# A change to a kernel

A Trainium2 kernel in raw Bass. Each change is traced through the code before it is run; then its result is given, and at the end why.

## The inputs

From the reference program:

~~~python
D_MODEL = 1024
BATCH = 1
SEQ = 512
DEPTH = 1
DEC_BATCH = 8
DEC_SEQ = 1
PAST_LEN = 512
PAGE_SIZE = 128
SB_HEADS = 8
SB_HEAD_DIM = 64
SB_BLOCK = 128
SB_BIAS_INIT = -7.0
GDN_HEADS = 8
GDN_K_DIM = 64
GDN_V_DIM = 64
GDN_CONV = 4
GDN_CHUNK = 64
N_MEM = 256
MEM_HEADS = 4
MEM_HEAD_DIM = 128
N_EXPERTS = 64
TOP_K = 8
N_GROUPS = 8
TOPK_GROUPS = 4
D_EXPERT = 256
D_SHARED = 256
ROUTE_SCALE = 2.5
MOE_BLOCK = 64
DN_ALPHA = (2 * DEPTH) ** 0.25
DN_BETA = (8 * DEPTH) ** -0.25
LN_EPS = 1e-5
RMS_EPS = 1e-6
L2_EPS = 1e-6
SB_W = SB_HEADS * SB_HEAD_DIM
GDN_QK_W = GDN_HEADS * GDN_K_DIM
GDN_V_W = GDN_HEADS * GDN_V_DIM
GDN_CONV_W = 2 * GDN_QK_W + GDN_V_W
MEM_W = MEM_HEADS * MEM_HEAD_DIM
N_BRANCH = 3
IN_SPLITS = (SB_W, SB_W, SB_W, GDN_CONV_W, GDN_V_W, GDN_HEADS, GDN_HEADS, MEM_W, N_BRANCH * D_MODEL)
D_IN = sum(IN_SPLITS)
kernel_name = 'hybrid_sb_gdn_mem_moe_decode_step'
~~~

The reference program's inputs, by name, type and shape:

~~~text
x_prompt: float32 [1, 512, 1024]
x_sample: float32 [8, 1, 1024]
cache_sb_k: float32 [40, 128, 8, 64]
cache_sb_v: float32 [40, 128, 8, 64]
page_table: int32 [8, 4]
state_gdn: float32 [8, 8, 64, 64]
state_gdn_conv: float32 [8, 3, 1536]
cache_mem_k: float32 [8, 256, 4, 128]
cache_mem_v: float32 [8, 256, 4, 128]
mem_prompt: float32 [1, 256, 1024]
w_in: float32 [1024, 7184]
sb_logit_bias: float32 [8]
conv_w: float32 [4, 1536]
gdn_A_log: float32 [8]
gdn_dt_bias: float32 [8]
gdn_norm_w: float32 [64]
w_mem_k: float32 [1024, 512]
w_mem_v: float32 [1024, 512]
w_br_sb: float32 [512, 1024]
w_br_gdn: float32 [512, 1024]
w_br_mem: float32 [512, 1024]
w_o: float32 [1024, 1024]
ln1_g: float32 [1024]
ln1_b: float32 [1024]
w_router: float32 [1024, 64]
router_bias: float32 [64]
w_exp_gate: float32 [64, 1024, 256]
w_exp_up: float32 [64, 1024, 256]
w_exp_down: float32 [64, 256, 1024]
w_sh_gate: float32 [1024, 256]
w_sh_up: float32 [1024, 256]
w_sh_down: float32 [256, 1024]
ln2_g: float32 [1024]
ln2_b: float32 [1024]
~~~

## The kernel

This version passes the check below. Parts that the changes do not touch are left out, as marked.

~~~python
import numpy as np
from contextlib import ExitStack
import concourse.bass as bass
import concourse.mybir as mybir
F32 = mybir.dt.float32
I32 = mybir.dt.int32
ALU = mybir.AluOpType
ACT = mybir.ActivationFunctionType
AX = mybir.AxisListType
P = 128
D = 1024
KC = D // P
SEQ = 512
NB = 8
T = SEQ + NB
TH = T // 2
NT = SEQ // P
H = 8
HD = 64
MH = 4
NM = 256
# ... lines 22 to 33 left out
NE = 64
NG = 8
DE = 256
# ... lines 37 to 42 stand in the diff
NW = 4
ALPHA = 2.0 ** 0.25
LN_EPS = 1e-5
# ... lines 46 to 52 left out
        self.eng, self.sem, self.n, self.off = eng, sem, 0, 0
# ... lines 54 to 62 left out
def tok_tiles():
    return [(t * P, P) for t in range(NT)] + [(SEQ, NB)]
def exp_ln_table(nc):
    nc.scalar.preload_act_table_set("natural_log_exp_and_others")
def phase_load(nc, g, x):
    s_const, s_zero, s_bones, s_tp, s_cp = (g.sem(n) for n in
# ... lines 69 to 71 left out
    with ExitStack() as ctx:
        xt = ctx.enter_context(nc.sbuf_tensor("x_rows", [P, NT + 1, D], F32))
        mt = ctx.enter_context(nc.sbuf_tensor("mem_rows", [P, 2, D], F32))
        rows = [(xt[:, t, :], P) for t in range(NT)] + [(xt[0:NB, NT, :], NB)] + [(mt[:, m, :], P) for m in range(2)]
# ... lines 76 to 78 left out
        block = ctx.enter_context(nc.Block())
# ... lines 80 to 93 left out
        def _(pool):
# ... lines 95 to 101 left out
            pool.affine_select(out=g.ident[:, :], in_=g.ident[:, :], compare_op=ALU.not_equal, fill=1.0,
                               base=0, pattern=[[-1, P]], channel_multiplier=1).then_inc(s_const, 1)
            pool.affine_select(out=g.UT[:, :], in_=g.UT[:, :], compare_op=ALU.is_ge, fill=0.0,
                               base=0, pattern=[[1, P]], channel_multiplier=-1).then_inc(s_const, 1)
            pool.affine_select(out=g.UTs[:, :], in_=g.UTs[:, :], compare_op=ALU.is_gt, fill=0.0,
                               base=0, pattern=[[1, P]], channel_multiplier=-1).then_inc(s_const, 1)
            pool.affine_select(out=g.TRI[:, :], in_=g.TRI[:, :], compare_op=ALU.is_ge, fill=0.0,
                               base=0, pattern=[[-1, P]], channel_multiplier=1).then_inc(s_const, 1)
            for n in range(7):
# ... lines 111 to 115 left out
                pool.affine_select(out=v, in_=v, compare_op=ALU.is_ge, fill=0.0, base=0,
                                   pattern=[[-2 * s, nb], [0, s]], channel_multiplier=1).then_inc(s_zero, 1)
                pool.wait_ge(s_zero, 13 + 3 * n)
# ... lines 119 to 125 stand in the diff
            for n, (src, m) in enumerate(rows):
                pe.wait_ge(land[n], 16)
                if n >= 2:
# ... lines 129 to 144 left out
def phase_proj(nc, g, x):
# ... lines 146 to 153 left out
    s_w = [g.sem(f"in_w{i}_loaded") for i in range(2)]
    s_kv = [g.sem(f"in_kv{i}_loaded") for i in range(4)]
    wv = x["w_in"].rearrange("(p k) n -> p k n", k=KC)
    flat = lambda v: v.rearrange("p a b c -> p (a b c)")
    def kv_total(m):
        return sum(16 * (PG if (i // NB) % 2 == 0 else 1) for i in range(m % 4, m + 1, 4))
    with ExitStack() as ctx:
        sb = lambda n, sh, d=F32: ctx.enter_context(nc.sbuf_tensor("in_" + n, sh, d))
        W = [sb(f"w{i}", [P, KC, 256]) for i in range(2)]
        KV = [g.OT[:, 4 * i:4 * i + 4, 0:SEQ] for i in range(3)] + [g.VT[:, :, :]]
        prod = g.MKV
        tab = sb("table", [1, NB * PG], I32)
# ... lines 166 to 170 left out
        block = ctx.enter_context(nc.Block())
        @block.sync
        def _(sp):
# ... lines 174 to 176 left out
            def cached(m):
                kind, b, dst = m // NB, m % NB, KV[m % 4]
# ... lines 179 to 205 left out
        def _(pool):
# ... lines 207 to 209 left out
            for j in range(4):
                pool.affine_select(out=mask_sb[:, :], in_=mask_sb[:, :], compare_op=ALU.not_equal, fill=1.0, base=-40 * j,
                                   pattern=[[-1, H], [0, HD]], channel_multiplier=1).then_inc(s["fills"], 1)
                pool.affine_select(out=mask_mem[:, :], in_=mask_mem[:, :], compare_op=ALU.not_equal, fill=1.0, base=-36 * j,
                                   pattern=[[-1, MH], [0, P]], channel_multiplier=1).then_inc(s["fills"], 1)
                pool.wait_ge(s["fills"], 3 + 2 * (j + 1))
            pool.sem_inc(s["masks_ready"], 1)
        @block.tensor
        def _(pe):
            def rows(j):
# ... lines 220 to 260 left out
            def mem_turn():
                pe.wait_ge(s["mem_scores"], 1)
                for m in range(2):
                    ins = nc.tensor.transpose(g.PS[0:NB * MH, 5, m * P:(m + 1) * P], sd[:, m, :, :].rearrange("p b h -> p (b h)"), g.ident[:, :])
                ins.then_inc(s["mem_t"], 1)
            def mem_turn_back():
                pe.wait_ge(s["mem_p"], 1)
# ... lines 268 to 274 stand in the diff
                if n >= 2:
                    pe.wait_ge(s["chunk_copied"], n - 1)
                c = n % 2
# ... lines 278 to 304 left out
        def _(act):
            link = Link(act, s["alink"])
            exp_ln_table(nc)
            for n in range(NCK):
# ... lines 309 to 320 left out
                if n == 18:
                    act.wait_ge(s["mem_max"], 1)
                    nc.scalar.activation(pm[:, :], g.PS[0:32, 5, 0:NM], ACT.Exp, bias=st1[:, 0:1], scale=SC,
                                         accum_out=st2[:, 0:1]).then_inc(s["mem_exp"], 1)
# ... lines 325 to 402 left out
        block = ctx.enter_context(nc.Block())
# ... lines 404 to 465 left out
        block = ctx.enter_context(nc.Block())
# ... lines 467 to 509 left out
        block = ctx.enter_context(nc.Block())
# ... lines 511 to 619 left out
        block = ctx.enter_context(nc.Block())
# ... lines 621 to 681 left out
        self.nc, self.g, self.first, self.count, self.bank = nc, g, first, count, bank
# ... lines 683 to 722 left out
        sb = lambda n, s: ctx.enter_context(nc.sbuf_tensor(n, s, F32))
# ... lines 724 to 729 left out
        block = ctx.enter_context(nc.Block())
# ... lines 731 to 845 left out
def phase_gdn(nc, g, y):
# ... lines 847 to 854 left out
    with ExitStack() as ctx:
        sb = lambda n, sh: ctx.enter_context(nc.sbuf_tensor("gdn_" + n, sh, F32))
        E, MT, QK, X, XT, Y = (sb(n, [P, H, P]) for n in ("E", "MT", "QK", "X", "XT", "Y"))
        MS = [sb(f"MS{i}", [P, H, P]) for i in range(2)]
        KE, KTL, VN, O = (sb(n, [P, SBW]) for n in ("KE", "KTL", "VN", "O"))
        NW = sb("NW", [P, 4, P])
# ... lines 861 to 865 left out
        quarter = lambda b: g.PS[:, b, 0:4 * HD].rearrange("p (c e) -> p c e", e=HD)
        OS, VP = (lambda o: quarter(4 if o else 7)), (lambda o: quarter(5 if o else 6))
        block = ctx.enter_context(nc.Block())
# ... lines 869 to 1060 left out
def phase_sample(nc, g, x, y):
# ... lines 1062 to 1065 left out
    BH = NB * H
    with ExitStack() as ctx:
        sb = lambda n, sh, d=F32: ctx.enter_context(nc.sbuf_tensor("smp_" + n, sh, d))
# ... lines 1069 to 1076 left out
        rows, gt = sb("rows", [BH, 4, HD]), sb("gt", [BH, 2])
# ... lines 1078 to 1080 left out
        block = ctx.enter_context(nc.Block())
# ... lines 1082 to 1216 left out
        block = ctx.enter_context(nc.Block())
# ... lines 1218 to 1263 left out
        ins = nc.vector.bn_stats(stats[0:m, h, :], src[:, h * 512:(h + 1) * 512])
# ... lines 1265 to 1267 left out
    link(nc.vector.scalar_tensor_tensor(out=dst, in0=src, scalar=agg[0:m, 0:1], in1=gain[0:m, :], op0=ALU.subtract, op1=ALU.mult))
    return nc.vector.scalar_tensor_tensor(out=dst, in0=dst, scalar=rstd[0:m, 0:1], in1=shift[0:m, :], op0=ALU.mult, op1=ALU.add)
def phase_out(nc, g, x):
# ... lines 1271 to 1274 left out
    tiles = tok_tiles()
    with ExitStack() as ctx:
        sb = lambda n, sh: ctx.enter_context(nc.sbuf_tensor("out_" + n, sh, F32))
        W, xr = g.BW, sb("x", [P, 2, D])
        gain, shift, stats, agg, rstd = sb("gain", [P, D]), sb("shift", [P, D]), sb("stats", [P, 2, 6]), sb("agg", [P, 2]), sb("rstd", [P, 1])
        block = ctx.enter_context(nc.Block())
# ... lines 1281 to 1294 left out
        def _(pe):
# ... lines 1296 to 1306 left out
            def transposes(t):
                t0, m = tiles[t]
# ... lines 1309 to 1322 left out
        def _(act):
            link = Link(act, s_al)
            def copy_ht(t):
                t0, m = tiles[t]
                act.wait_ge(s_tp, t + 1)
                src = g.PS[:, 4 + 2 * (t % 2):6 + 2 * (t % 2), :].rearrange("p b (k m) -> p (b k) m", m=P)[:, :, 0:m]
                nc.scalar.activation(g.XT[:, :, t0:t0 + m], src, ACT.Copy).then_inc(s_cp, 1)
# ... lines 1330 to 1351 left out
def expert_gate_up(sp, x, dst, e, sem):
    for j, w in enumerate((x["w_exp_gate"], x["w_exp_up"])):
        sp.dma_start(dst[:, j, :, :], w[e].rearrange("o (p k) f -> p (o k) f", k=KC)).then_inc(sem, 16)
# ... lines 1355 to 1364 stand in the diff
        sb = lambda n, sh, d=F32: ctx.enter_context(nc.sbuf_tensor("rt_" + n, sh, d))
# ... lines 1366 to 1385 stand in the diff
        def _(sp):
            sp.dma_start(wr[:, :, :], x["w_router"].rearrange("(p k) n -> p k n", k=KC)).then_inc(s["w_loaded"], 16)
# ... lines 1388 to 1400 stand in the diff
            for t, (t0, m) in enumerate(tiles):
                for k in range(KC):
                    ins = nc.tensor.matmul(g.PS[0:m, 0, t * NE:(t + 1) * NE], g.XT[:, k, t0:t0 + m], wr[:, k, :],
                                           start=k == 0, stop=k == KC - 1)
            ins.then_inc(s["logits_done"], 1)
            def gate_up(t):
                t0, m = tiles[t]
# ... lines 1408 to 1411 left out
                ins.then_inc(s["gu_done"], 1)
            def down(t):
                t0, m = tiles[t]
                pe.wait_ge(s["sh_ready"], t + 1)
                for j in range(2):
                    ins = nc.tensor.transpose(g.PS[:, 5, j * P:j * P + m], sg[0:m, t, j::2], g.ident[0:m, 0:m])
                ins.then_inc(s["ht_done"], 1)
                pe.wait_ge(s["ht_copied"], t + 1)
                if t >= 1:
                    pe.wait_ge(s["y_copied"], t)
                for h in range(2):
# ... lines 1423 to 1453 stand in the diff
            act.wait_ge(s["init"], 1)
            nc.scalar.activation(SC[:, 0:4, :], g.PS[:, 0, 0:4 * NE].rearrange("p (t e) -> p t e", e=NE), ACT.Sigmoid).then_inc(s["scores_ready"], 1)
            nc.scalar.activation(SC[0:NB, 4, :], g.PS[0:NB, 0, 4 * NE:5 * NE], ACT.Sigmoid).then_inc(s["scores_ready"], 1)
            for t, (t0, m) in enumerate(tiles):
                act.wait_ge(s["gu_done"], t + 1)
                nc.scalar.activation(sg[0:m, t, :], g.PS[0:m, 3 + t % 2, 0:DE], ACT.Silu).then_inc(s["sg_ready"], 1)
                nc.scalar.activation(su[0:m, t, :], g.PS[0:m, 3 + t % 2, DE:2 * DE], ACT.Copy).then_inc(s["su_ready"], 1)
            for t, (t0, m) in enumerate(tiles):
                act.wait_ge(s["ht_done"], t + 1)
                nc.scalar.activation(sht[:, :, 0:m], g.PS[:, 5, 0:2 * P].rearrange("p (j m) -> p j m", j=2)[:, :, 0:m], ACT.Copy).then_inc(s["ht_copied"], 1)
                act.wait_ge(s["y_done"], t + 1)
                nc.scalar.activation(g.ACC[0:m, t, :], g.PS[0:m, 6:8, :].rearrange("p b n -> p (b n)"), ACT.Copy).then_inc(s["y_copied"], 1)
        @block.gpsimd
# ... lines 1467 to 1491 stand in the diff
            link(V.tensor_tensor(BI[:, :, :], SC[:, :, :], g.rb_bc[:, :].unsqueeze(1).to_broadcast([P, 5, NE]), ALU.add))
            for t in range(5):
                for q in range(NG):
                    ins = V.max(M8[:, t, q, :], BI[:, t, q * 8:(q + 1) * 8])
# ... lines 1496 to 1506 stand in the diff
            link(V.tensor_tensor(e8(BI[:, :, :]), e8(BI[:, :, :]), g8(cnt[:, :, :]), ALU.mult))
            link(V.tensor_scalar(cnt[:, :, :], cnt[:, :, :], BIG, -BIG, ALU.mult, ALU.add))
            link(V.tensor_tensor(e8(BI[:, :, :]), e8(BI[:, :, :]), g8(cnt[:, :, :]), ALU.add))
            for t in range(5):
                ins = V.max(m8[:, t, :], BI[:, t, :])
            link(ins)
            for t in range(5):
                ins = V.match_replace(T1[:, t, :], m8[:, t, :], BI[:, t, :], -3.0 * BIG)
# ... lines 1515 to 1582 stand in the diff
        block = ctx.enter_context(nc.Block())
        h_quarters = g.h_dram.rearrange("t (a c) -> (t a) c", a=4)
        rows_of = lambda b: g.PS[0:CAP, 5:7, :] if b else g.PS[0:CAP, 0:2, :]
        gate0, up0 = (lambda b: g.PS[0:CAP, 2 + b, 0:P]), (lambda b: g.PS[0:CAP, 2 + b, P:2 * P])
# ... lines 1587 to 1589 left out
        def _(sp):
            sp.dma_start(hrow, g.h_dram[0:SEQ, :].rearrange("(t p) d -> p t d", p=P)).then_inc(s["residual_rows"], 16)
            sp.dma_start(hsmp[:, :], g.h_dram[SEQ:T, :]).then_inc(s["residual_rows"], 16)
            with sp.Fori(0, BODY) as i:
                for b in range(NW):
                    sp.wait_ge(s["gu_done"], i * NW + b + 1)
                    expert_gate_up(sp, x, WG[b], bass.ds(i * NW + NW + b, 1), s_gu[b])
                    sp.wait_ge(s["y_done"], i * NW + b + 1)
                    expert_down(sp, x, WD[b], bass.ds(i * NW + NW + b, 1), s_d[b])
            total = sp.value_load(g.over[0:1, NE:NE + 1], min_val=0, max_val=NOV)
            sp.wait_ge(s["y_done"], NE)
            sp.sem_inc(s["o_y"], 1)
# ... lines 1602 to 1609 left out
        def _(pool):
            def indices(dst, src, count):
                pool.tensor_copy(dst, src).then_inc(s["icol"], 1)
                pool.wait_ge(s["icol"], count)
                pool.sem_inc(s["icol_seen"], 1)
            def gather(u, sem):
                for q in range(XG):
                    pool.indirect_dma_start(out=xg[u][:, q, :], out_offset=None, in_=h_quarters,
                                            in_offset=bass.IndirectOffsetOnAxis(ap=gcol[u][:, q:q + 1], axis=0),
                                            bounds_check=4 * T - 1, oob_is_err=False).then_inc(sem, 16)
            def scatter(b, sem):
                pool.indirect_dma_start(out=g.y_dram, out_offset=bass.IndirectOffsetOnAxis(ap=scol[b][0:CAP, :], axis=0),
                                        in_=yy[b][:, :], in_offset=None,
                                        bounds_check=T * TOPK - 1, oob_is_err=False).then_inc(sem, 16)
            gidx = lambda u, c: (gcol[u][:, :], g.gslots[:, :, c].rearrange("p q o -> p (q o)"))
            sidx = lambda b, c: (scol[b][0:CAP, :], g.slots[0:CAP, c])
            col = lambda i, u: bass.ds(i * NW + u, 1) if not isinstance(i, int) else slice(i * NW + u, i * NW + u + 1)
            def step(i, u, last=False):
                if not last:
                    pool.wait_ge(s["xt_copied"], i * NW + u + 2)
                    indices(*gidx((u + 1) % NW, col(i, NW + u + 1)), i * 2 * NW + NW + 2 * u + 2)
                    gather((u + 1) % NW, s_x[(u + 1) % NW])
                if not isinstance(i, int) or i * NW + u >= 2:
                    pool.wait_ge(s_y[u % 2], i * 16 * NW // 2 + 16 * (u // 2))
                indices(*sidx(u % 2, col(i, u)), i * 2 * NW + NW + 2 * u + 3 if not last else (i + 1) * NW + NE - NW + u + 1)
# ... lines 1635 to 1644 stand in the diff
            for u in range(NW):
                step(0, u)
            with pool.Fori(1, BODY - 1) as i:
                for u in range(NW):
                    step(i, u)
            for u in range(2 * NW):
                step(BODY - 1, u, last=u >= NW - 1)
            for b in range(2):
# ... lines 1653 to 1663 stand in the diff
                        pool.wait_ge(s["o_stored"], i * 16 + 16)
                        pool.sem_inc(s["o_free"], 1)
        @block.tensor
        def _(pe):
            def gate_up_products(b, w):
                for k in range(KC):
                    for j, (row_major, col_major) in enumerate(((gate0(b), gate1(b)), (up0(b), up1(b)))):
                        first, last = k == 0 and j == 0, k == KC - 1 and j == 1
# ... lines 1672 to 1684 left out
            def gate_up(i, u):
                pe.wait_ge(s_gu[u % NW], i * 32 + 32 * (u // NW + 1))
                pe.wait_ge(s["xt_copied"], i * NW + u + 1)
                pe.wait_ge(s["h_ready"], i * NW + u + 1)
                gate_up_products(u % 2, u % NW).then_inc(s["gu_done"], 1)
            def h_t(i, u):
                pe.wait_ge(s["h_ready"], i * NW + u + 3)
                h_transpose(u % 2).then_inc(s["ht_done"], 1)
            def down(i, u):
                pe.wait_ge(s_d[u % NW], i * 16 + 16 * (u // NW + 1))
                pe.wait_ge(s["ht_copied"], i * NW + u + 1)
                if not isinstance(i, int) or i * NW + u >= 2:
                    pe.wait_ge(s["y_copied"], i * NW + u - 1)
                down_products(u % 2, u % NW).then_inc(s["y_done"], 1)
# ... lines 1699 to 1727 left out
        def _(act):
# ... lines 1729 to 1757 left out
            for b in range(2):
                act.wait_ge(s_y[b], 16 * NE // 2)
# ... lines 1760 to 1768 left out
        def _(dve):
# ... lines 1770 to 1776 left out
            def rows_t(i, u):
                dve.wait_ge(s_x[u % NW], i * 16 * XG + 16 * XG * (u // NW + 1))
                if not isinstance(i, int) or i * NW + u >= 2:
                    dve.wait_ge(s["gu_done"], i * NW + u - 1)
                transpose_rows(u % 2, u % NW).then_inc(s["xt_copied"], 1)
            def gated(i, u):
                dve.wait_ge(s["silu_ready"], i * NW + u + 1)
                if not isinstance(i, int) or i * NW + u >= 2:
                    dve.wait_ge(s["y_done"], i * NW + u - 1)
                gate(u % 2).then_inc(s["h_ready"], 1)
            def ht_copy(i, u):
                dve.wait_ge(s["ht_done"], i * NW + u + 1)
                copy_ht(u % 2).then_inc(s["ht_copied"], 1)
            def step(i, u):
# ... lines 1791 to 1798 stand in the diff
            gated(0, 0)
            def residual(t, src):
                m = tok_tiles()[t][1]
# ... lines 1802 to 1821 left out
            with dve.If(total > 0):
                with dve.Fori(0, NOV) as i:
                    with dve.If(total > i):
                        dve.wait_ge(s["o_gathered"], i * 16 * XG + 16 * XG)
# ... lines 1826 to 1830 left out
def phase_final(nc, g, x, y):
# ... lines 1832 to 1841 left out
    tiles = [(p, t, *tok_tiles()[t]) for p, t in enumerate((0, NT, 1, 2, 3))]
    with ExitStack() as ctx:
        sb = lambda n, sh: ctx.enter_context(nc.sbuf_tensor("fin_" + n, sh, F32))
# ... lines 1845 to 1848 left out
        block = ctx.enter_context(nc.Block())
# ... lines 1850 to 1910 left out
        def _(dve):
# ... lines 1912 to 1915 left out
            nc.vector.tensor_copy(swt[:, :], g.PS[0:NB * TOPK, 6, 0:NB]).then_inc(s_wtc, 1)
# ... lines 1917 to 1936 left out
def build(nc, x, y, stop=99):
    g = Shared()
    phase_sems = []
    def sem(name):
        phase_sems.append(nc.alloc_semaphore(name=name))
        return phase_sems[-1]
    def end_phase():
        nc.clear_and_free_semaphores(phase_sems)
        nc.all_engine_barrier(sem_only=True)
        phase_sems.clear()
# ... lines 1947 to 1953 stand in the diff
        g.PS = ctx.enter_context(nc.psum_tensor("PS", [P, 8, 512], F32))
        g.ident, g.UT, g.UTs, g.TRI, g.ones, g.nones, g.bones = (
            sb(n, [P, P]) for n in ("ident", "UT", "UTs", "TRI", "ones", "nones", "bones"))
        g.LM = sb("LM", [P, 7, P])
        g.one_c, g.eps_l2, g.eps_ln = (sb(n, [P, 1])[:, :] for n in ("one_c", "eps_l2", "eps_ln"))
        g.iota_p, g.iota_e = sb("iota_p", [P, 1], I32), sb("iota_e", [P, NE], I32)
        g.A_bc, g.dt_bc, g.sbb_bc, g.rb_bc = (sb(n, [P, w]) for n, w in
                                              (("A_bc", H), ("dt_bc", H), ("sbb_bc", H), ("rb_bc", NE)))
# ... lines 1962 to 1968 stand in the diff
            g.OT, g.PT = ms("OT", [P, 12, T]), ms("PT", [P, NCH, T])
            with ExitStack() as att:
                ab = alloc(att)
                g.BA, g.XS, g.CW = ab("BA", [16, T]), ab("XS", [NB, GT0]), ab("CW", [P, 12, 4])
# ... lines 1973 to 1976 left out
                with nc.sbuf_tensor("MT", [P, KC, NM], F32) as MT:
# ... lines 1978 to 2009 left out
            g.s_bw = [nc.alloc_semaphore(name=f"branch_w{i}_loaded") for i in range(3)]
# ... lines 2011 to 2017 left out
        g.ACC = sb("ACC", [P, NT + 1, D])
        wts = ExitStack()
# ... lines 2020 to 2026 stand in the diff
        phase_moe(nc, g, x)
        end_phase()
# ... lines 2029 to 2031 left out
INPUTS = ("x_prompt", "x_sample", "cache_sb_k", "cache_sb_v", "page_table", "state_gdn", "state_gdn_conv", "cache_mem_k",
# ... lines 2033 to 2041 left out
def kernel(**inputs):
# ... lines 2043 to 2046 left out
    x = {n: nc.dram_tensor("in_" + n, arrays["in_" + n].shape, mybir.dt.from_np(arrays["in_" + n].dtype),
                                             kind="ExternalInput").ap() for n in INPUTS}
# ... lines 2049 to 2052 left out
~~~

## The check

Each version is built for the chip and then run in the instruction-level simulator with its race detector on. The run must end, and the outputs must be finite and agree with the reference within bounds. A version can fail by a data race, a semaphore race, a deadlock, NaN or inf, wrong values, a read of memory that it has not written, or a refusal by the build. The simulator fills memory that was never written with NaN and refuses most reads of bytes that still belong to an earlier tile. The race detector takes semaphore waits and drains, with what follows from them, as order. Queue order serves between TensorE's matmuls and transposes, except in the row-tile case below; on another engine it does not order a compute instruction's write after an earlier compute instruction's read, whatever the distance. It also counts as data races, when nothing orders them, two engines on one PSUM bank and 32-partition quadrant, reads included; two matmuls from different row tiles of one tiling mode into one bank and quadrant; and two Pool instructions in which different Q7 cores both read or both write the same 16 partitions, the cores being counted from each operand's start partition. A wait on an engine's compute instruction covers its earlier compute instructions. Most reads of SBUF or PSUM bytes last written under another tensor's name are refused, padding included.

## Change 1, to the kernel above

~~~diff
--- before.py
+++ after.py
@@ -37,6 +37,7 @@
 TOPK = 8
 CAP = 96
 XG = CAP // 32
+NONE = 8191
 DQ = D // 4
 NOV = T * TOPK // CAP
 NBLK = NE + NOV
@@ -119,7 +120,7 @@
                 pool.affine_select(out=v, in_=v, compare_op=ALU.is_ge, fill=0.0, base=s - 1,
                                    pattern=[[2 * s, nb], [0, s]], channel_multiplier=-1).then_inc(s_zero, 1)
             pool.iota(g.iota_p[:, :], pattern=[[0, 1]], base=0, channel_multiplier=1).then_inc(s_const, 1)
-            pool.iota(g.iota_e[:, :], pattern=[[CAP, NE]], base=0, channel_multiplier=0).then_inc(s_const, 1)
+            pool.iota(g.iota_e[:, :], pattern=[[NONE + 1, NE]], base=2 * NONE + 1, channel_multiplier=0).then_inc(s_const, 1)
         @block.tensor
         def _(pe):
             pe.wait_ge(s_const, 1)
@@ -268,7 +269,6 @@
                 for m in range(2):
                     ins = nc.tensor.transpose(g.PS[:, 4, m * 32:(m + 1) * 32], pm[:, m * P:(m + 1) * P], g.ident[0:32, 0:32])
                 ins.then_inc(s["mem_pt"], 1)
-            pe.wait_ge(s["masks_ready"], 1)
             for n in range(NCK):
                 if n % 2 == 0:
                     pe.wait_ge(s_w[n // 2 % 2], 16 * (n // 4 + 1))
@@ -1355,10 +1355,10 @@
 def expert_down(sp, x, dst, e, sem):
     sp.dma_start(dst[:, :, :], x["w_exp_down"][e].rearrange("o (j p) n -> p (o j) n", j=2)).then_inc(sem, 16)
 def phase_route(nc, g, x):
-    names = ("w_loaded", "init", "tok0", "logits_done", "scores_ready", "chosen", "ranks_done", "dest_ready",
-             "over_ready", "over_t", "table_cleared", "scattered", "table_in", "table_t", "slots_ready", "link",
+    names = ("w_loaded", "init", "tok0", "logits_done", "scores_ready", "chosen", "ranks_done", "labels_ready", "labels_turned",
+             "over_ready", "over_t", "table_spread", "table_t", "slots_ready", "gcol_ready", "link",
              "gu_done", "sg_ready", "su_ready", "sh_ready", "ht_done", "ht_copied", "y_done", "y_copied",
-             "sw_loaded", "table_spread")
+             "sw_loaded", "x_zeroed")
     s = {n: g.sem("rt_" + n) for n in names}
     tiles = tok_tiles()
     with ExitStack() as ctx:
@@ -1366,20 +1366,22 @@
         wr = sb("wr", [P, KC, NE])
         wgu, wd = sb("wgu", [P, 2, KC, DE]), sb("wd", [P, 2, D])
         SC, BI, M, DP, T1 = (sb(n, [P, 5, NE]) for n in ("SC", "BI", "M", "DP", "T1"))
+        one320 = sb("one320", [P, 5, NE])
+        first = sb("first", [P, 5])
         M8 = sb("M8", [P, 5, NG, 8])
         gs, cnt = sb("gs", [P, 5, NG]), sb("cnt", [P, 5, NG])
-        A, B = sb("A", [P, 5, NG, NG]), sb("B", [P, 5, NG, NG])
+        AB = sb("AB", [P, 2, 5, NG, NG])
+        A, B = AB[:, 0, :, :, :], AB[:, 1, :, :, :]
+        lab = AB[0:NE, :, :, :, :].rearrange("p a t q r -> p (a t q r)")[:, 0:T]
+        tabr = M8[0:NE, :, :, :].rearrange("p t q e -> p (t q e)")[:, 0:CAP]
         low, lowi = sb("low", [P, NG, NG]), sb("lowi", [P, NG, NG], I32)
         m8, den = sb("m8", [P, 5, 8]), sb("den", [P, 5])
         cn, ex, inc, ofs, ie, one64 = (sb(n, [P, NE]) for n in ("cn", "ex", "inc", "ofs", "ie", "one64"))
         oe, ip = sb("oe", [P, 2]), sb("ip", [P, 1])
-        quarter, qi = sb("quarter", [P, 1]), sb("qi", [P, 1], I32)
-        tabq = sb("tabq", [NBLK, XG, 4, 32])
-        tok, dk = sb("tok", [P, 5, TOPK]), sb("dk", [P, 5, 8])
-        toki = sb("toki", [P, 5, TOPK], I32)
-        didx = sb("didx", [P, 5, TOPK], I32)
-        free = sb("free", [NBLK, CAP])
-        tabr = sb("tabr", [NBLK, CAP])
+        qi = sb("qi", [P, 1], I32)
+        tabq = sb("tabq", [NE, XG, 4, 32])
+        dk = sb("dk", [P, 5, 8])
+        ki, toki = sb("ki", [P, 5, TOPK], I32), sb("toki", [P, 5, TOPK], I32)
         sg, su, sht = sb("sg", [P, 5, DE]), sb("su", [P, 5, DE]), sb("sht", [P, 2, P])
         block = ctx.enter_context(nc.Block())
         @block.sync
@@ -1388,13 +1390,9 @@
             for j, w in enumerate((x["w_sh_gate"], x["w_sh_up"])):
                 sp.dma_start(wgu[:, j, :, :], w.rearrange("(p k) f -> p k f", k=KC)).then_inc(s["sw_loaded"], 16)
             sp.dma_start(wd[:, :, :], x["w_sh_down"].rearrange("(p j) n -> p j n", j=2)).then_inc(s["sw_loaded"], 16)
-            sp.wait_ge(s["init"], 3)
-            sp.dma_start(g.slot_dram.rearrange("(b p) o -> b (p o)", p=CAP), free[:, :]).then_inc(s["table_cleared"], 16)
             for b in range(NW):
                 expert_gate_up(sp, x, g.WG[b], slice(b, b + 1), g.s_gu[b])
                 expert_down(sp, x, g.WD[b], slice(b, b + 1), g.s_d[b])
-            sp.wait_ge(s["scattered"], 16 * 40)
-            sp.dma_start(tabr[:, :], g.slot_dram.rearrange("(b p) o -> b (p o)", p=CAP)).then_inc(s["table_in"], 16)
         @block.tensor
         def _(pe):
             pe.wait_ge(s["w_loaded"], 16)
@@ -1423,31 +1421,40 @@
                     for j in range(2):
                         ins = nc.tensor.matmul(g.PS[0:m, 6 + h, :], sht[:, j, 0:m], wd[:, j, h * 512:(h + 1) * 512], start=j == 0, stop=j == 1)
                 ins.then_inc(s["y_done"], 1)
+            def labels():
+                pe.wait_ge(s["labels_ready"], 1)
+                for t, (t0, m) in enumerate(tiles):
+                    ins = nc.tensor.transpose(g.PS[0:NE, 1 + t // 4, (t % 4) * P:(t % 4) * P + m], DP[0:m, t, :], g.ident[0:m, 0:m])
+                ins.then_inc(s["labels_turned"], 1)
+            def table():
+                pe.wait_ge(s["table_spread"], 1)
+                nc.tensor.transpose(g.PS[0:CAP, 1, 0:NE], tabr, g.ident[0:NE, 0:NE])
+                for q in range(XG):
+                    ins = nc.tensor.transpose(g.PS[:, 1, (q + 1) * P:(q + 1) * P + NE], tabq[:, q, :, :].rearrange("b a j -> b (a j)"), g.ident[0:NE, 0:NE])
+                ins.then_inc(s["table_t"], 1)
+            def ranks():
+                for t in range(5):
+                    kt = tiles[t][1]
+                    nc.tensor.matmul(g.PS[:, 0, t * NE:(t + 1) * NE], g.TRI[0:kt, :], M[0:kt, t, :], start=True, stop=t == 4)
+                    for j in range(t + 1, 5):
+                        kj = tiles[j][1]
+                        nc.tensor.matmul(g.PS[:, 0, t * NE:(t + 1) * NE], g.nones[0:kj, :], M[0:kj, j, :], start=False, stop=j == 4)
+                for t in range(5):
+                    kt = tiles[t][1]
+                    ins = nc.tensor.matmul(g.PS[:, 2, P:P + NE], g.ones[0:kt, :], M[0:kt, t, :], start=t == 0, stop=t == 4)
+                ins.then_inc(s["ranks_done"], 1)
             pe.wait_ge(s["sw_loaded"], 48)
             for t in range(2):
                 gate_up(t)
-            pe.wait_ge(s["chosen"], 1)
-            for t in range(5):
-                kt = tiles[t][1]
-                nc.tensor.matmul(g.PS[:, 1, t * NE:(t + 1) * NE], g.UTs[0:kt, :], M[0:kt, t, :], start=True, stop=t == 0)
-                for j in range(t):
-                    nc.tensor.matmul(g.PS[:, 1, t * NE:(t + 1) * NE], g.ones[:, :], M[:, j, :], start=False, stop=j == t - 1)
-            for t in range(5):
-                kt = tiles[t][1]
-                ins = nc.tensor.matmul(g.PS[:, 2, 0:NE], g.ones[0:kt, :], M[0:kt, t, :], start=t == 0, stop=t == 4)
-            ins.then_inc(s["ranks_done"], 1)
+            labels()
             for t in range(2, 5):
                 gate_up(t)
+            ranks()
+            table()
+            for t in range(5):
+                down(t)
             pe.wait_ge(s["over_ready"], 1)
             nc.tensor.transpose(g.PS[0:1, 2, 256:256 + 64], oe[0:64, 0:1], g.ident[0:64, 0:64]).then_inc(s["over_t"], 1)
-            for t in range(5):
-                down(t)
-            pe.wait_ge(s["table_in"], 16)
-            nc.tensor.transpose(g.PS[0:CAP, 0, 0:NBLK], tabr[:, :], g.ident[0:NBLK, 0:NBLK])
-            pe.wait_ge(s["table_spread"], 1)
-            for q in range(XG):
-                ins = nc.tensor.transpose(g.PS[:, 1, q * P:q * P + NBLK], tabq[:, q, :, :].rearrange("b a j -> b (a j)"), g.ident[0:NBLK, 0:NBLK])
-            ins.then_inc(s["table_t"], 1)
         @block.scalar
         def _(act):
             act.wait_ge(s["logits_done"], 1)
@@ -1467,25 +1474,35 @@
         def _(pool):
             pool.memset(SC[:, 4, :], 0.5).then_inc(s["init"], 1)
             pool.memset(one64[:, :], 1.0).then_inc(s["init"], 1)
-            pool.memset(free[:, :], float(T * TOPK)).then_inc(s["init"], 1)
+            pool.memset(one320[:, :, :], 1.0).then_inc(s["init"], 1)
             pool.iota(lowi[:, :, :], pattern=[[1, NG], [-1, NG]], base=0, channel_multiplier=0).then_inc(s["tok0"], 1)
             pool.iota(toki[:, :, :], pattern=[[P * TOPK, 5], [1, TOPK]], base=0, channel_multiplier=TOPK).then_inc(s["tok0"], 1)
-            pool.wait_ge(s["dest_ready"], 1)
-            pool.wait_ge(s["table_cleared"], 16)
-            for t, (t0, m) in enumerate(tiles):
-                for k in range(8):
-                    pool.indirect_dma_start(out=g.slot_dram, out_offset=bass.IndirectOffsetOnAxis(ap=didx[0:m, t, k:k + 1], axis=0),
-                                            in_=tok[0:m, t, k:k + 1], in_offset=None).then_inc(s["scattered"], 16)
+            pool.wait_ge(s["slots_ready"], 1)
+            for u in range(NW):
+                pool.tensor_copy(g.gcol[u][:, :], g.gslots[:, :, u]).then_inc(s["gcol_ready"], 1)
+            for u in range(NW):
+                pool.wait_ge(s["x_zeroed"], u + 1)
+                pool.wait_ge(s["gcol_ready"], NW)
+                for q in range(XG):
+                    pool.indirect_dma_start(out=g.xg[u][:, q, :], out_offset=None, in_=g.h_dram.rearrange("t (a c) -> (t a) c", a=4),
+                                            in_offset=bass.IndirectOffsetOnAxis(ap=g.gcol[u][:, q:q + 1], axis=0),
+                                            bounds_check=4 * T - 1, oob_is_err=False).then_inc(g.s_x[u], 16)
         @block.vector
         def _(dve):
             link = Link(dve, s["link"])
             V = nc.vector
             dve.wait_ge(s["tok0"], 2)
-            V.tensor_copy(tok[:, :, :], toki[:, :, :])
+            for u in range(NW):
+                V.memset(g.xg[u][:, :, :], 0.0).then_inc(s["x_zeroed"], 1)
+            V.tensor_copy(g.otok[:, :, :], toki[:, :, :])
             V.tensor_copy(ip[:, :], g.iota_p[:, :])
             link(V.tensor_scalar(qi[:, :], g.iota_p[:, :], 5, None, ALU.logical_shift_right))
-            V.tensor_copy(quarter[:, :], qi[:, :])
+            V.tensor_copy(g.quarter[:, :], qi[:, :])
             V.tensor_copy(ie[:, :], g.iota_e[:, :])
+            V.tensor_scalar(g.otok4[:, :], g.otok[:, :, 0], 0.5, None, ALU.mult)
+            for t in range(5):
+                ins = V.tensor_scalar(first[:, t:t + 1], g.otok[:, t, 0:1], float(9 + 8 * t), None, ALU.add)
+            link(ins)
             link(V.tensor_copy(low[:, :, :], lowi[:, :, :]))
             link(V.tensor_scalar(low[:, :, :], low[:, :, :], 0.0, None, ALU.is_gt))
             dve.wait_ge(s["scores_ready"], 2)
@@ -1496,11 +1513,11 @@
             link(ins)
             link(V.tensor_tensor(gs[:, :, :], M8[:, :, :, 0], M8[:, :, :, 1], ALU.add))
             gi, gj = gs[:, :, :].unsqueeze(3).to_broadcast([P, 5, NG, NG]), gs[:, :, :].unsqueeze(2).to_broadcast([P, 5, NG, NG])
-            V.tensor_tensor(A[:, :, :, :], gj, gi, ALU.is_gt)
-            link(V.tensor_tensor(B[:, :, :, :], gj, gi, ALU.is_equal))
-            link(V.tensor_tensor(B[:, :, :, :], B[:, :, :, :], low[:, :, :].unsqueeze(1).to_broadcast([P, 5, NG, NG]), ALU.mult))
-            link(V.tensor_tensor(A[:, :, :, :], A[:, :, :, :], B[:, :, :, :], ALU.add))
-            link(V.tensor_reduce(cnt[:, :, :], A[:, :, :, :], AX.X, ALU.add))
+            V.tensor_tensor(A, gj, gi, ALU.is_gt)
+            link(V.tensor_tensor(B, gj, gi, ALU.is_equal))
+            link(V.tensor_tensor(B, B, low[:, :, :].unsqueeze(1).to_broadcast([P, 5, NG, NG]), ALU.mult))
+            link(V.tensor_tensor(A, A, B, ALU.add))
+            link(V.tensor_reduce(cnt[:, :, :], A, AX.X, ALU.add))
             link(V.tensor_scalar(cnt[:, :, :], cnt[:, :, :], 4.0, None, ALU.is_lt))
             e8 = lambda v: v.rearrange("p t (q e) -> p (t q) e", e=8)
             g8 = lambda v: v.rearrange("p t q -> p (t q)").unsqueeze(2).to_broadcast([P, 5 * NG, 8])
@@ -1515,68 +1532,80 @@
             link(ins)
             V.tensor_tensor(M[:, :, :], T1[:, :, :], BI[:, :, :], ALU.is_lt).then_inc(s["chosen"], 1)
             dve.wait_ge(s["chosen"], 1)
+            dve.wait_ge(s["init"], 3)
+            flat = lambda v: v.rearrange("p t e -> p (t e)")
+            link(V.tensor_tensor_scan(flat(T1[:, :, :]), flat(one320[:, :, :]), flat(M[:, :, :]), 0.0, ALU.mult, ALU.add))
+            link(V.scalar_tensor_tensor(out=T1[:, :, :], in0=T1[:, :, :], scalar=-1.0, in1=first[:, :].unsqueeze(2).to_broadcast([P, 5, NE]),
+                                        op0=ALU.mult, op1=ALU.add))
+            V.tensor_tensor(DP[:, :, :], T1[:, :, :], M[:, :, :], ALU.mult).then_inc(s["labels_ready"], 1)
             link(V.tensor_tensor(SC[:, :, :], SC[:, :, :], M[:, :, :], ALU.mult))
             link(V.tensor_reduce(den[:, :], SC[:, :, :], AX.X, ALU.add))
             link(V.reciprocal(den[:, :], den[:, :]))
             link(V.tensor_scalar(den[:, :], den[:, :], ROUTE_SCALE, None, ALU.mult))
             link(V.tensor_tensor(SC[:, :, :], SC[:, :, :], den[:, :].unsqueeze(2).to_broadcast([P, 5, NE]), ALU.mult))
-            dve.wait_ge(s["ranks_done"], 1)
-            link(V.tensor_copy(cn[:, :], g.PS[:, 2, 0:NE]))
-            link(V.tensor_scalar(ex[:, :], cn[:, :], float(CAP), None, ALU.is_gt))
-            for q in range(2, (T - 1) // CAP + 1):
-                link(V.scalar_tensor_tensor(out=ex[:, :], in0=cn[:, :], scalar=float(q * CAP), in1=ex[:, :], op0=ALU.is_gt, op1=ALU.add))
-            dve.wait_ge(s["init"], 2)
-            link(V.tensor_tensor_scan(inc[:, :], one64[:, :], ex[:, :], 0.0, ALU.mult, ALU.add))
-            link(V.tensor_tensor(ofs[:, :], inc[:, :], ex[:, :], ALU.subtract))
-            link(V.tensor_scalar(ofs[:, :], ofs[:, :], float(CAP), float(CAP * (NE - 1)), ALU.mult, ALU.add))
-            link(V.tensor_tensor(ofs[:, :], ofs[:, :], ie[:, :], ALU.subtract))
-            R = g.PS[:, 1, 0:5 * NE].rearrange("p (t e) -> p t e", e=NE)
-            wide = lambda v: v.unsqueeze(1).to_broadcast([P, 5, NE])
-            link(V.tensor_scalar(T1[:, :, :], R, float(CAP), None, ALU.is_ge))
-            link(V.tensor_tensor(T1[:, :, :], T1[:, :, :], wide(ofs[:, :]), ALU.mult))
-            link(V.tensor_tensor(T1[:, :, :], T1[:, :, :], R, ALU.add))
-            link(V.tensor_tensor(T1[:, :, :], T1[:, :, :], wide(ie[:, :]), ALU.add))
-            link(V.scalar_tensor_tensor(out=DP[:, :, :], in0=T1[:, :, :], scalar=1.0, in1=M[:, :, :], op0=ALU.add, op1=ALU.mult))
-            for t in range(5):
-                ins = V.max(dk[:, t, :], DP[:, t, :])
-            link(ins)
-            V.tensor_scalar(didx[:, :, :], dk[:, :, :], -1.0, None, ALU.add).then_inc(s["dest_ready"], 1)
-            link(V.tensor_scalar(T1[:, 0, :], inc[:, :], ip[:, 0:1], 0.0, ALU.is_le, ALU.add, accum_out=oe[:, 0:1]))
-            V.tensor_scalar(oe[:, 0:1], oe[:, 0:1], float(NE - 1), None, ALU.min).then_inc(s["over_ready"], 1)
+            dve.wait_ge(s["labels_turned"], 1)
+            link(V.tensor_copy(lab, g.PS[0:NE, 1:3, :].rearrange("p b n -> p (b n)")[:, 0:T]))
+            for r in range(CAP // 8):
+                link(V.max(tabr[:, 8 * r:8 * r + 8], lab))
+                if r < CAP // 8 - 1:
+                    link(V.match_replace(lab, tabr[:, 8 * r:8 * r + 8], lab, -1.0))
+            link(V.tensor_scalar(tabq[:, 0, :, :].rearrange("b a j -> b (a j)")[:, 0:CAP], tabr, 0.5, 8192.0, ALU.is_lt, ALU.mult))
+            link(V.scalar_tensor_tensor(out=tabr, in0=tabr, scalar=-1.0, in1=tabq[:, 0, :, :].rearrange("b a j -> b (a j)")[:, 0:CAP],
+                                        op0=ALU.add, op1=ALU.add))
+            V.tensor_copy(tabq[:, :, :, :], tabr.rearrange("b (q j) -> b q j", q=XG).unsqueeze(2).to_broadcast([NE, XG, 4, 32])).then_inc(s["table_spread"], 1)
             for t, (t0, m) in enumerate(tiles):
                 dve.wait_ge(s["sg_ready"], t + 1)
                 dve.wait_ge(s["su_ready"], t + 1)
                 V.tensor_tensor(sg[0:m, t, :], sg[0:m, t, :], su[0:m, t, :], ALU.mult).then_inc(s["sh_ready"], 1)
-            V.tensor_copy(g.over[0:1, 64:65], inc[0:1, NE - 1:NE])
-            dve.wait_ge(s["over_t"], 1)
-            V.tensor_copy(g.over[0:1, 0:64], g.PS[0:1, 2, 256:256 + 64])
+            dve.wait_ge(s["table_t"], 1)
+            V.tensor_copy(g.slots[0:CAP, :], g.PS[0:CAP, 1, 0:NE])
+            link(V.tensor_copy(g.gslots[:, :, :], g.PS[:, 1, P:P + XG * P].rearrange("p (q b) -> p q b", b=P)[:, :, 0:NE]))
+            link(V.tensor_scalar(g.gslots[:, :, :], g.gslots[:, :, :], 3, None, ALU.logical_shift_right))
+            V.tensor_scalar(g.gslots[:, :, :], g.gslots[:, :, :], 4.0, g.quarter[:, 0:1], ALU.mult, ALU.add).then_inc(s["slots_ready"], 1)
+            dve.wait_ge(s["ranks_done"], 1)
+            link(V.tensor_copy(cn[:, :], g.PS[:, 2, P:P + NE]))
+            link(V.tensor_scalar(ex[:, :], cn[:, :], float(CAP), None, ALU.is_gt))
+            for q in range(2, (T - 1) // CAP + 1):
+                link(V.scalar_tensor_tensor(out=ex[:, :], in0=cn[:, :], scalar=float(q * CAP), in1=ex[:, :], op0=ALU.is_gt, op1=ALU.add))
+            link(V.tensor_tensor_scan(inc[:, :], one64[:, :], ex[:, :], 0.0, ALU.mult, ALU.add))
+            link(V.tensor_scalar(T1[:, 0, :], inc[:, :], ip[:, 0:1], 0.0, ALU.is_le, ALU.add, accum_out=oe[:, 0:1]))
+            V.tensor_scalar(oe[:, 0:1], oe[:, 0:1], float(NE - 1), None, ALU.min).then_inc(s["over_ready"], 1)
+            link(V.tensor_tensor(ofs[:, :], inc[:, :], ex[:, :], ALU.subtract))
+            link(V.tensor_scalar(ofs[:, :], ofs[:, :], float(CAP), float(-1 - CAP - NONE), ALU.mult, ALU.add))
+            R = g.PS[:, 0, 0:5 * NE].rearrange("p (t e) -> p t e", e=NE)
+            wide = lambda v: v.unsqueeze(1).to_broadcast([P, 5, NE])
+            link(V.scalar_tensor_tensor(out=T1[:, :, :], in0=R, scalar=-1.0, in1=wide(ofs[:, :]), op0=ALU.mult, op1=ALU.add))
+            link(V.scalar_tensor_tensor(out=T1[:, :, :], in0=R, scalar=float(-CAP - 1), in1=T1[:, :, :], op0=ALU.is_le, op1=ALU.mult))
+            link(V.tensor_tensor(T1[:, :, :], T1[:, :, :], wide(ie[:, :]), ALU.add))
+            link(V.tensor_tensor(DP[:, :, :], T1[:, :, :], M[:, :, :], ALU.mult))
+            for t in range(5):
+                ins = V.max(dk[:, t, :], DP[:, t, :])
+            link(ins)
+            link(V.tensor_copy(ki[:, :, :], dk[:, :, :]))
+            V.tensor_scalar(g.didx[:, :, :], ki[:, :, :], NONE, None, ALU.bitwise_and)
             for t in range(5):
                 for k in range(8):
                     ins = V.scalar_tensor_tensor(out=T1[:, t, :], in0=DP[:, t, :], scalar=dk[:, t, k:k + 1], in1=SC[:, t, :],
                                                  op0=ALU.is_equal, op1=ALU.mult, accum_out=g.wk[:, t, k:k + 1])
                     link(ins)
-            dve.wait_ge(s["table_in"], 16)
-            V.tensor_copy(tabq[:, :, :, :], tabr[:, :].rearrange("b (q j) -> b q j", q=XG).unsqueeze(2).to_broadcast([NBLK, XG, 4, 32])).then_inc(s["table_spread"], 1)
-            dve.wait_ge(s["table_t"], 1)
-            V.tensor_copy(g.slots[0:CAP, :], g.PS[0:CAP, 0, 0:NBLK])
-            link(V.tensor_copy(g.gslots[:, :, :], g.PS[:, 1, 0:XG * P].rearrange("p (q b) -> p q b", b=P)[:, :, 0:NBLK]))
-            link(V.tensor_scalar(g.gslots[:, :, :], g.gslots[:, :, :], 3, None, ALU.logical_shift_right))
-            V.tensor_scalar(g.gslots[:, :, :], g.gslots[:, :, :], 4.0, quarter[:, 0:1], ALU.mult, ALU.add).then_inc(s["slots_ready"], 1)
+            V.tensor_copy(g.over[0:1, 64:65], inc[0:1, NE - 1:NE])
+            dve.wait_ge(s["over_t"], 1)
+            link(V.tensor_copy(g.over[0:1, 0:64], g.PS[0:1, 2, 256:256 + 64]))
 def phase_moe(nc, g, x):
-    names = ("xt_copied", "gu_done", "silu_ready", "h_ready", "ht_done", "ht_copied", "y_done",
+    names = ("o_clear", "o_cleared", "o_quarter", "o_scattered", "o_rows", "xt_copied", "gu_done", "silu_ready", "h_ready", "ht_done", "ht_copied", "y_done",
              "y_copied", "o_gathered", "o_w", "o_xtc", "o_gu", "o_silu", "o_h", "o_ht", "o_htc", "o_y",
              "o_yc", "o_stored", "icol", "icol_seen", "o_free", "x_zeroed", "residual_rows", "residual_added")
     s = {n: g.sem("moe_" + n) for n in names}
-    s_x = [g.sem(f"moe_x{i}_gathered") for i in range(NW)]
+    s_x, xg, gcol = g.s_x, g.xg, g.gcol
     s_gu, s_d, WG, WD = g.s_gu, g.s_d, g.WG, g.WD
     s_y = [g.sem(f"moe_y{i}_stored") for i in range(2)]
     with ExitStack() as ctx:
         sb = lambda n, sh: ctx.enter_context(nc.sbuf_tensor("moe_" + n, sh, F32))
-        xg, xt = [sb(f"x{i}", [P, XG, DQ]) for i in range(NW)], [sb(f"xt{i}", [P, KC, CAP]) for i in range(2)]
+        xt = [sb(f"xt{i}", [P, KC, CAP]) for i in range(2)]
+        free, orow, otok = sb("over_free", [NOV, CAP]), sb("over_row", [P, 1]), sb("over_token", [P, XG])
         sg, hh = [sb(f"sg{i}", [CAP, P]) for i in range(2)], [sb(f"h{i}", [CAP, P]) for i in range(2)]
         sgt, ht = [sb(f"sgt{i}", [P, CAP]) for i in range(2)], [sb(f"ht{i}", [P, 2, CAP]) for i in range(2)]
         yy = [sb(f"y{i}", [CAP, D]) for i in range(2)]
-        gcol = [ctx.enter_context(nc.sbuf_tensor(f"moe_gcol{i}", [P, XG], I32)) for i in range(NW)]
         scol = [ctx.enter_context(nc.sbuf_tensor(f"moe_scol{i}", [P, 1], I32)) for i in range(2)]
         hrow = g.XT[:, :, :].rearrange("p k t -> p (k t)")[:, 0:NT * D].rearrange("p (t d) -> p t d", d=D)
         hsmp = sb("h_sample", [NB, D])
@@ -1635,10 +1664,7 @@
                 pool.wait_ge(s["y_copied"], i * NW + u + 1)
                 pool.sem_inc(s["icol_seen"], 1)
                 scatter(u % 2, s_y[u % 2])
-            for u in range(NW):
-                pool.wait_ge(s["x_zeroed"], u + 1)
-                indices(*gidx(u, slice(u, u + 1)), u + 1)
-                gather(u, s_x[u])
+            pool.sem_inc(s["icol"], NW)
             pool.wait_ge(s["xt_copied"], 1)
             indices(*gidx(0, slice(NW, NW + 1)), NW + 1)
             gather(0, s_x[0])
@@ -1653,11 +1679,31 @@
                 pool.wait_ge(s_y[b], 16 * NE // 2)
             total = pool.value_load(g.over[0:1, NE:NE + 1], min_val=0, max_val=NOV)
             with pool.If(total > 0):
+                pool.memset(free[:, :], float(NONE)).then_inc(s["o_clear"], 1)
+                pool.wait_ge(s["o_clear"], 1)
+                for dram in (g.slot_dram, g.tok_dram):
+                    pool.dma_start(dram.rearrange("(b p) o -> b (p o)", p=CAP), free[:, :]).then_inc(s["o_cleared"], 16)
+                pool.wait_ge(s["o_cleared"], 32)
+                for t, (t0, m) in enumerate(tok_tiles()):
+                    for k in range(TOPK):
+                        for dram, value in ((g.slot_dram, g.otok[0:m, t, k:k + 1]), (g.tok_dram, g.otok4[0:m, t:t + 1])):
+                            pool.indirect_dma_start(out=dram, out_offset=bass.IndirectOffsetOnAxis(ap=g.didx[0:m, t, k:k + 1], axis=0),
+                                                    in_=value, in_offset=None, bounds_check=NOV * CAP - 1, oob_is_err=False).then_inc(s["o_scattered"], 16)
+                pool.wait_ge(s["o_scattered"], 16 * 2 * 5 * TOPK)
                 with pool.Fori(0, NOV) as i:
                     with pool.If(total > i):
-                        indices(*gidx(0, bass.ds(i + NE, 1)), i * 2 + 2 * NE + 1)
+                        with nc.allow_non_contiguous_dma(reason="slots of one overflow block"):
+                            pool.dma_start(orow[0:CAP, :], g.slot_dram[bass.ds(i * CAP, CAP), :]).then_inc(s["o_rows"], 16)
+                            for a in range(4):
+                                pool.dma_start(otok[32 * a:32 * a + 32, :], g.tok_dram[bass.ds(i * CAP, CAP), :].rearrange("(q j) o -> j (q o)", j=32)).then_inc(s["o_rows"], 16)
+                        pool.wait_ge(s["o_rows"], i * 80 + 80)
+                        pool.sem_inc(s["icol_seen"], 1)
+                        pool.tensor_tensor(otok[:, :], otok[:, :], g.quarter[:, 0:1].to_broadcast([P, XG]), ALU.add).then_inc(s["o_quarter"], 1)
+                        pool.wait_ge(s["o_quarter"], i + 1)
+                        pool.sem_inc(s["icol_seen"], 1)
+                        indices(gcol[0][:, :], otok[:, :], i * 2 + 2 * NE + 1)
                         gather(0, s["o_gathered"])
-                        indices(*sidx(0, bass.ds(i + NE, 1)), i * 2 + 2 * NE + 2)
+                        indices(scol[0][0:CAP, :], orow[0:CAP, :], i * 2 + 2 * NE + 2)
                         pool.wait_ge(s["o_yc"], i + 2)
                         pool.sem_inc(s["icol_seen"], 1)
                         scatter(0, s["o_stored"])
@@ -1791,8 +1837,6 @@
                 ht_copy(i, u)
                 rows_t(i, u + 2)
                 gated(i, u + 1)
-            for u in range(NW):
-                nc.vector.memset(xg[u][:, :, :], 0.0).then_inc(s["x_zeroed"], 1)
             dve.sem_inc(s["h_ready"], 2)
             rows_t(0, 0)
             rows_t(0, 1)
@@ -1947,7 +1991,8 @@
     g.sem = sem
     g.h_dram = nc.dram_tensor("scratch_h", [T, D], F32, kind="Internal").ap()
     g.y_dram = nc.dram_tensor("scratch_expert_rows", [T * TOPK, D], F32, kind="Internal").ap()
-    g.slot_dram = nc.dram_tensor("scratch_slot_tokens", [NBLK * CAP, 1], F32, kind="Internal").ap()
+    g.slot_dram = nc.dram_tensor("scratch_over_rows", [NOV * CAP, 1], F32, kind="Internal").ap()
+    g.tok_dram = nc.dram_tensor("scratch_over_tokens", [NOV * CAP, 1], F32, kind="Internal").ap()
     with ExitStack() as ctx:
         alloc = lambda c: lambda n, s, d=F32: c.enter_context(nc.sbuf_tensor(n, s, d))
         sb = alloc(ctx)
@@ -1962,7 +2007,8 @@
         g.nw_col = sb("nw_col", [P, 1])
         g.S = sb("S", [P, 4, HD])
         g.wk = sb("wk", [P, 5, TOPK])
-        g.slots, g.gslots, g.over = sb("slots", [P, NBLK], I32), sb("gather_slots", [P, XG, NBLK], I32), sb("over", [1, NE + 1], I32)
+        g.slots, g.gslots, g.over = sb("slots", [P, NE], I32), sb("gather_slots", [P, XG, NE], I32), sb("over", [1, NE + 1], I32)
+        g.didx, g.otok, g.otok4, g.quarter = sb("over_index", [P, 5, TOPK], I32), sb("over_rows", [P, 5, TOPK]), sb("over_tokens", [P, 5]), sb("quarter", [P, 1])
         g.XT = sb("XT", [P, KC, T])
         with ExitStack() as mix:
             ms = alloc(mix)
@@ -2020,7 +2066,8 @@
         ctx.enter_context(wts)
         wb = alloc(wts)
         g.WG, g.WD = [wb(f"w_gu{i}", [P, 2, KC, DE]) for i in range(NW)], [wb(f"w_d{i}", [P, 2, D]) for i in range(NW)]
-        g.s_gu, g.s_d = ([nc.alloc_semaphore(name=f"expert_{n}{i}_loaded") for i in range(NW)] for n in ("gu", "d"))
+        g.xg, g.gcol = [wb(f"rows{i}", [P, XG, DQ]) for i in range(NW)], [wb(f"gather_index{i}", [P, XG], I32) for i in range(NW)]
+        g.s_gu, g.s_d, g.s_x = ([nc.alloc_semaphore(name=f"expert_{n}{i}_loaded") for i in range(NW)] for n in ("gu", "d", "x"))
         phase_route(nc, g, x)
         end_phase()
         if stop == 9: return
~~~

### Trace

1. Hunks in order.
 - `NONE = 8191`; `g.iota_e` becomes 8192·e + 16383.
 - phase_proj: PE loses `pe.wait_ge(s["masks_ready"], 1)`; Pool's increment stays.
 - route names and tensors: `one320`, `first`, `AB` with views `A`, `B`, `lab`; `tabr` as a view of `M8`; `tabq` with NE rows.
 - sync: table clear and read-back removed.
 - PE: `labels` (banks 1, 2), `ranks` (banks 0, 2), `table` (bank 1), `over_t` (bank 2), in a new order.
 - Pool: scatters replaced by index copies and first gathers into `g.xg`.
 - DVE: label scan, sorted table, slots, then ranks.
 - moe: overflow table built at run time; `xg`, `gcol`, `s_x` are shared; four first gathers removed.
 - build: `slot_dram`, `tok_dram` and the new shared tensors.

2. Labels. `otok[:, t, 0]` is 8·(128t+p), and `first` adds 9+8t. The scan runs over 320 entries, so in tile t it gives 8t+r with r = 1..8. The label is 8·token + 9 − r: for token 0 it is 8 down to 1, for token 519 it is 4160 down to 4153. Label minus one is the row 8·token + (8−r). Does that match the k of `wk`? `dk` sorts by 8192·e, highest expert first, so r = 8 gets k = 0. The two agree.

3. Empty slots. Labels replaced by −1.0, or zeros, satisfy `is_lt` 0.5 and become at least 8192−1−1 = 8190. For gathers, 8190>>3 = 1023, times 4 is 4092, above 2079 and skipped. For scatters, 8190 exceeds 4159 and is skipped. Empty slots are harmless. `dk` stays below 2^20, exact in fp32.

4. Waits for new names. `one320` is covered by `dve.wait_ge(s["init"], 3)`, the third memset. `g.xg` is zeroed before each `x_zeroed` wait on Pool. `gcol` is guarded by `gcol_ready` at NW. `tabr` reuses `M8`, the same tensor, whose last reader was the linked `gs` sum. `lab` covers 520 of the 640 elements per partition of `AB`, read last by the linked `cnt` reduce.

5. PSUM in route, bank by bank. `labels` writes tiles 0 to 3 into `PS[0:64, 1, ...]`, and tile 4 into `PS[0:64, 2, 0:8]` because `1 + t // 4` is 2. DVE reads them with `V.tensor_copy(lab, g.PS[0:NE, 1:3, :]...[:, 0:T])`, so it reads bank 1 whole and bank 2 columns 0 to 7, quadrants 0 and 1. Its start is held by `dve.wait_ge(s["labels_turned"], 1)`, which is correct for the write before it.

6. What does PE do after `labels_turned`? The order is `labels()`, `gate_up(2)`, `gate_up(3)`, `gate_up(4)`, `ranks()`, `table()`. `ranks` has no wait of its own. Its last loop writes `g.PS[:, 2, P:P + NE]`: bank 2, all four quadrants, columns 128 to 191. Bank 2 quadrants 0 and 1 are therefore shared with the DVE copy of step 5. Does anything hold `ranks` until that copy is done?

7. Candidates. The wait on `table_spread`, which DVE posts after the copy, stands in `table()`, after `ranks()`. `labels_ready` precedes the copy. The removed `chosen` wait preceded it also. The remaining candidates are the waits in `gate_up`, lines 1408 to 1411, left out. Its banks are 3 + t%2, and the printed readers of those banks are ScalarE's Silu and Copy, which post `sg_ready` and `su_ready`. That printed ScalarE loop waits only on `gu_done`, so it carries no knowledge of DVE's copy. `sh_ready` would carry it, but it guards SBUF tiles `sg[0:m, t, :]`, separate for each t, and not the PSUM bank. The hidden lines cannot be read; the printed resources give them no reason to name a DVE semaphore.

8. Consequence. DVE's read of bank 2, which comes after the five normalisation operations on `SC` and `den` ahead of `labels_turned`, and PE's write of it, which comes after three gate-up groups, have nothing printed that orders them. Disjoint columns do not help: the Trainium skill's PSUM page says that two engines on one bank and 32-partition quadrant collide whatever the addresses. The old order had no such pair: nothing of DVE's read banks 1 or 2 before `ranks_done`.

9. Other PSUM pairs. `ranks` into bank 0: ScalarE's sigmoid reads of bank 0 come before `scores_ready`, which DVE waits for before `labels_ready`; PE waits for that. `table` into bank 1 waits for `table_spread`, after the `lab` copy. `over_t` into bank 2 waits for `over_ready`, after the `cn` copy. These three close; only `ranks` against `lab` stays open.

10. The removed `masks_ready` wait. Pool writes `mask_sb` and `mask_mem`; their readers stand in left-out lines. If a reader drew its order from PE's wait, a second race appears, earlier in the kernel. The printed lines show no replacement, and none settles it.

11. moe. Pool replaces four index copies by `pool.sem_inc(s["icol"], NW)`, so the count of NW+1 for the next index is kept. The overflow loop adds two `icol_seen` increments for each block. `o_rows` grows by 5·16 = 80 for each block, matching `i * 80 + 80`. Overflow scatters number 2·5·8 = 80, matching `16 * 2 * 5 * TOPK`.

12. Operands. `bitwise_and` runs on the int32 `ki`; the transposes are fp32 into fp32 PSUM; Pool reads no PSUM. No refusal shows. The SBUF total cannot be formed.

13. Weighing. The values check out by hand. The unordered bank 2 pair, `ranks` write against the `lab` read, does not depend on data, and the detector judges by order rather than by luck of timing. The masks wait is a further possible race of the same kind. The forecast is a data race.

Verdict before the run: it fails with a data race (chance of passing: 10 in 100).

### Result

The version failed with a data race.

~~~text
PsumBankConflict: PSUM bank conflict (core 0): PE WRITE(PS) and the earlier DVE READ(PS) both use PSUM bank 2, partitions 0-31, and nothing orders them: the earlier instruction is DVE instruction #648 and engine PE is only synchronized with DVE instructions through #642.
Prior Instruction I-6714 : DVE TensorCopy wait:S[rt_labels_turned]>=1 out=[dt.float32@rt_AB_set:[[640, 64], [1, 520]]] in=[dt.float32@PS_set+512:[[4096, 64], [1, 520]]]  update:S[rt_link]++1
Current Instruction I-6443 :  PE Matmult out=[dt.float32@PS_set+1152:[[4096, 128], [1, 64]]] in=[dt.float32@rt_M_set:[[320, 128], [1, 64]], dt.float32@ones_set:[[128, 128], [1, 128]]] start_tensor_calc=True stop_tensor_calc=False tile_size=(128, 128) tile_position=(0, 0) 
~~~

## Trying a fix

Steps 6 to 8 found it. DVE #648 is the `lab` copy; PE knows DVE only through #642, `labels_ready`. Offset 1152 is bank 2, column 128, in `ranks`. Calling `table()` first supplies the wait on `table_spread`, posted after that copy, without a new semaphore.

~~~diff
--- before.py
+++ after.py
@@ -1450,6 +1450,6 @@
             for t in range(2, 5):
                 gate_up(t)
+            table()
             ranks()
-            table()
             for t in range(5):
                 down(t)
~~~

`table_spread` follows the linked `lab` copy, so all of `ranks` is ordered after it. DVE waits for `table_t` before `ranks_done`, and posts `table_spread` without needing either, so no cycle appears. The DVE reads after `table_t` lie in bank 1, while `ranks` writes banks 0 and 2. The overflow path and the shared gather buffers remain untested and could hide a second fault; the masks lie in an earlier phase that the run likely got past. Chance of passing: 85 in 100.

The patched version passed the check.

The pass confirms that the wait in `table()`, now ahead of `ranks()`, cures the fault; no chip run was made. It adds more order than needed: `ranks` waits for the whole sort, not only the copy. "The DVE reads after `table_t` lie in bank 1" is false of later ones: `cn` reads bank 2 and `R` bank 0, both after `ranks_done`. No other printed place needs mending.

## Why change 1 failed

The rule is stated by the check, the message and the Trainium skill's PSUM page: two engines on one bank and 32-partition quadrant must be ordered, disjoint columns included. Before the change the count matmul used bank 2 too, but DVE read that bank only after `ranks_done`. By that page a chip has no arbitration: overlapping accesses raise `PSUM_COLLISION` and can return wrong data.

The trace in hindsight. The forecast was right. Steps 5 to 8 decided it, and they hold. Step 7 rested partly on the left-out body of `gate_up`; the message settles it, since it shows that no wait there carried the copy. Step 10's doubt about `masks_ready` also depended on left-out lines: the patched version leaves that wait out too and passed, so the check finds no race there. The patched version keeps the `icol_seen` increments of step 11.

To carry over. When an engine gains a read of a PSUM bank, look for a wait that covers that read's completion, directly or through later work, before another engine next reads or writes any column of that bank and quadrant; a wait that comes only in a later group of matmuls does not help.
